# A change to a kernel

A Trainium2 kernel in Tile for eight cores. Each change is traced through the code before it is run; then its result is given, and at the end why.

## The inputs

From the reference program:

~~~python
D_MODEL = 1024
BATCH = 1
SEQ = 256
DEPTH = 1
GRID_W = 64
CTX_LEN = 256
EPS = 1e-6
RET_HEADS = 4
RET_QK_DIM = 256
RET_V_DIM = 512
RET_CHUNK = 128
ATTN_HEADS = 8
ATTN_KV_HEADS = 2
ATTN_HEAD_DIM = 128
Q_BLOCK = 128
ROPE_THETA = 10000.0
N_EXPERTS = 32
TOP_K = 4
EXPERT_FF = 1024
SWIGLU_LIMIT = 7.0
SWIGLU_ALPHA = 1.702
RET_QK_W = RET_HEADS * RET_QK_DIM
RET_V_W = RET_HEADS * RET_V_DIM
ATTN_Q_W = ATTN_HEADS * ATTN_HEAD_DIM
ATTN_KV_W = ATTN_KV_HEADS * ATTN_HEAD_DIM
IN_SIZES = (RET_QK_W, RET_QK_W, RET_V_W, RET_V_W, ATTN_Q_W, ATTN_KV_W, ATTN_KV_W, D_MODEL, D_MODEL)
IN_WIDTH = sum(IN_SIZES)
kernel_name = 'hybrid_retention_gqa_moe_diffusion_block'
_drawn_inputs = setup_float32
def setup_float32(seed: int = 0) -> dict:
    key = jax.random.key(0)
    ks = jax.random.split(key, 24)
    f32 = jnp.float32
    def nrm(k, shape, scale):
        return jax.random.normal(k, shape, f32) * scale
    base = -np.log1p(-2.0 ** (-5.0 - np.arange(RET_HEADS)))
    raw = jnp.asarray(np.log(np.expm1(base)).astype(np.float32))
    return {
        'x': nrm(ks[0], (BATCH, SEQ, D_MODEL), 1.0),
        'c': nrm(ks[1], (BATCH, D_MODEL), 1.0),
        'ctx': nrm(ks[2], (BATCH, CTX_LEN, D_MODEL), 1.0),
        'c_ctx': nrm(ks[3], (D_MODEL,), 1.0),
        'norm1': 1.0 + nrm(ks[4], (DEPTH, D_MODEL), 0.01),
        'norm2': 1.0 + nrm(ks[5], (DEPTH, D_MODEL), 0.01),
        'w_ada': nrm(ks[6], (DEPTH, D_MODEL, 6 * D_MODEL), 0.5 * D_MODEL ** -0.5),
        'b_ada': nrm(ks[7], (DEPTH, 6 * D_MODEL), 0.01),
        'w_in': nrm(ks[8], (DEPTH, D_MODEL, IN_WIDTH), D_MODEL ** -0.5),
        'ret_decay_f': raw + nrm(ks[9], (DEPTH, RET_HEADS), 0.05),
        'ret_decay_b': raw + nrm(ks[10], (DEPTH, RET_HEADS), 0.05),
        'attn_q_norm': 1.0 + nrm(ks[11], (DEPTH, ATTN_HEAD_DIM), 0.01),
        'attn_k_norm': 1.0 + nrm(ks[12], (DEPTH, ATTN_HEAD_DIM), 0.01),
        'w_ret_o': nrm(ks[13], (DEPTH, RET_V_W, D_MODEL), RET_V_W ** -0.5),
        'w_attn_o': nrm(ks[14], (DEPTH, ATTN_Q_W, D_MODEL), ATTN_Q_W ** -0.5),
        'w_out': nrm(ks[15], (DEPTH, D_MODEL, D_MODEL), D_MODEL ** -0.5),
        'w_router': nrm(ks[16], (DEPTH, D_MODEL, N_EXPERTS), D_MODEL ** -0.5),
        'b_router': nrm(ks[17], (DEPTH, N_EXPERTS), 0.01),
        'w_exp_in': nrm(ks[18], (DEPTH, N_EXPERTS, D_MODEL, 2 * EXPERT_FF), D_MODEL ** -0.5),
        'b_exp_in': nrm(ks[19], (DEPTH, N_EXPERTS, 2 * EXPERT_FF), 0.01),
        'w_exp_out': nrm(ks[20], (DEPTH, N_EXPERTS, EXPERT_FF, D_MODEL), EXPERT_FF ** -0.5),
        'b_exp_out': nrm(ks[21], (DEPTH, N_EXPERTS, D_MODEL), 0.01),
    }
def setup_float32(seed=0):
    import zlib
    import numpy as np
    out = dict(_drawn_inputs(seed))
    spreads = {}
    factors = {'norm1': 7.471,
     'norm2': 3.955,
     'b_ada': 3.001,
     'attn_q_norm': 8.0,
     'attn_k_norm': 8.0,
     'b_router': 21.897,
     'b_exp_in': 21.419,
     'b_exp_out': 64.0}
    for name, (base, spread) in spreads.items():
        noise = np.random.default_rng([zlib.crc32(name.encode()), seed]).standard_normal(out[name].shape)
        drawn = base * np.exp(spread * noise) if base else spread * noise
        out[name] = __import__('jax').numpy.asarray(drawn.astype(out[name].dtype))
    for name, factor in factors.items():
        out[name] = (out[name] * factor).astype(out[name].dtype)
    return out
def setup_inputs():
    return {k: jnp.asarray(v).astype(jnp.bfloat16) for k, v in setup_float32(0).items()}
~~~

## The kernel

This version passes the check below. Parts that the changes do not touch are left out, as marked.

~~~python
import math
import numpy as np
import ml_dtypes
import concourse.bass as bass
from concourse import mybir
BF = mybir.dt.bfloat16
F32 = mybir.dt.float32
AF = mybir.ActivationFunctionType
OP = mybir.AluOpType
AX = mybir.AxisListType
ET = mybir.EngineType
G8 = [list(range(8))]
EIGHT = ("core_a", "core_b", "hbm")
EPS = 1e-6
CAP = 64
def input_shard_spec():
    return {
        "w_exp_in": (None, EIGHT, None, None),
        "w_exp_out": (None, EIGHT, None, None),
        "b_exp_in": (None, EIGHT, None),
        "b_exp_out": (None, None, EIGHT),
        "w_ret_o": (None, None, EIGHT),
        "w_attn_o": (None, None, EIGHT),
        "w_out": (None, None, EIGHT),
        "ret_decay_f": (None, ("core_a", "core_b")),
        "ret_decay_b": (None, ("core_a", "core_b")),
    }
# ... lines 28 to 45 left out
def _rope_attn():
    k = np.arange(128)
    f = 10000.0 ** (-(k % 32) / 32.0)
    sg = np.where((k % 64) < 32, -1.0, 1.0)
    top = (k < 64)[:, None]
    r, c = np.arange(4)[None, :], np.arange(64)[None, :]
    f, sg = f[:, None], sg[:, None]
    cr = np.where(top, np.cos(f * r), 1.0); cc = np.where(top, 1.0, np.cos(f * c))
    sr = np.where(top, sg * np.sin(f * r), sg); sc = np.where(top, 1.0, np.sin(f * c))
    return np.concatenate([cr, cc, sr, sc], axis=1).astype(np.float32)
C_ID, C_P64, C_P32, C_UP, C_IO = 0, 128, 256, 384, 512
C_CR, C_SR, C_CC, C_SC, C_END = 576, 580, 584, 648, 712
def kernel(tc, ins, outs):
# ... lines 59 to 66 left out
    def evac_eng(i):
        return dve if i % 2 == 0 else act
    def copy(i, out, in_):
        if i % 2 == 0:
            dve.tensor_copy(out=out, in_=in_)
        else:
            act.copy(out=out, in_=in_)
    def affine(i, out, in_, scale, bias):
        if i % 2 == 0:
            dve.tensor_scalar(out=out, in0=in_, scalar1=scale, scalar2=bias, op0=OP.mult, op1=OP.add)
        else:
            act.activation(out=out, in_=in_, func=AF.Identity, scale=scale, bias=bias)
    def allgather(o, i, pat, stream):
        with tc.collective(replica_groups=G8, shared_outs=[o], sems=1, stream=stream) as cc:
            inc = cc.remote_dma_broadcast_einops(o, i, remote_sem=cc.sems[0], repeat=pat)
            cc.wait_inc(cc.sems[0], inc, acquire=[o])
    kp = tc.alloc_tile_pool(name="keep", bufs=1)
    wp = tc.alloc_tile_pool(name="wexp", bufs=1)
    lt = tc.alloc_tile_pool(name="late", bufs=1)
    ap_ = tc.alloc_tile_pool(name="attn", bufs=1, side="right")
    pp = tc.alloc_tile_pool(name="ps1", bufs=8, space=bass.MemoryType.PSUM)
    def ps(shape, dt=F32):
        return pp.tile(shape, dt, tag="p", name="p")
    def small(shape, name, dt=F32):
        return ap_.tile(shape, dt, name=name)
    def T(shape, name, tag, dt=F32, bufs=1):
        return ap_.tile(shape, dt, name=name, tag=tag, bufs=bufs)
    EU = [(e, u) for e in range(4) for u in range(3)]
    wt = {}
    def load_unit(e, u, pl, tag, ks=range(8), hold=False):
        if (e, u) not in wt:
            wt[e, u] = pl.tile([128, 8192], BF, name=f"w_{e}_{u}", tag=tag)
        t = wt[e, u]
        if hold:
            dve.memset(t[:, ks[0] * 1024:ks[0] * 1024 + 1], 0.0)
        if (e, u) == (3, 2):
            for n in range(2):
                for k in range(0, 8, 2):
                    sp.dma_start(out=t[:, k * 1024:(k + 2) * 1024].rearrange("p (k f) -> p k f", k=2)[:, :, n * 512:(n + 1) * 512],
                                 in_=ins["w_exp_out"][0, e, k * 128:(k + 2) * 128, n * 512:(n + 1) * 512].rearrange(
                                     "(k p) f -> p k f", p=128))
            return
        for k in ks:
            if u < 2:
                src = ins["w_exp_in"][0, e, k * 128:(k + 1) * 128, :].rearrange("p (g h f) -> p g h f", g=2, h=2)[:, :, u, :]
                sp.dma_start(out=t[:, k * 1024:(k + 1) * 1024].rearrange("p (g f) -> p g f", g=2), in_=src)
            else:
                sp.dma_start(out=t[:, k * 1024:(k + 1) * 1024], in_=ins["w_exp_out"][0, e, k * 128:(k + 1) * 128, :])
    def rsqrt(out, in_, scale):
        act.activation(out=out, in_=in_, func=AF.Ln, scale=scale, bias=epst[:])
        act.activation(out=out, in_=out, func=AF.Exp, scale=-0.5)
    def sigmoid(out, in_):
        act.activation(out=out, in_=in_, func=AF.Exp, scale=-1.0)
        act.activation(out=out, in_=out, func=AF.Ln, bias=1.0)
        act.activation(out=out, in_=out, func=AF.Exp, scale=-1.0)
# ... lines 122 to 124 left out
    cs = ap_.tile([128, 2, 8], BF, name="cs")
    dec = ap_.tile([128, 2], BF, name="dec")
    wa1 = ap_.tile([128, 8, 256], BF, name="wa1", tag="wa1")
    ba1 = ap_.tile([128, 2], BF, name="ba1")
    cst = lt.tile([128, C_END], BF, name="cst")
    xs = ap_.tile([128, 4, 1024], BF, name="xs", tag="xs")
    n1 = ap_.tile([8, 128], BF, name="n1")
# ... lines 132 to 142 left out
    epst = kp.tile([128, 1], F32, name="epst")
    lsc = small([128, 1], "lsc")
    ones_b = lt.tile([128, 128], BF, name="ones_b")
    onesf2 = lt.tile([128, 128], F32, name="onesf2")
    ones_f = onesf2[0:1, :]
    idk = kp.tile([128, 128], BF, name="idk")
    identf = lt.tile([128, 128], F32, name="identf")
    p32f = ap_.tile([128, 128], F32, name="p32f")
# ... lines 151 to 153 left out
    wz = lt.tile([128, 512], BF, name="wz")
    dve.memset(wz[:], 0.0)
    def warm(n):
        o = ps([128, 512])
        for _ in range(n):
            pe.matmul(o[:], lhsT=wz[:, 0:128], rhs=wz[:], start=True, stop=True)
# ... lines 160 to 163 left out
    D = ap_.tile([128, 4, 256], BF, name="D")
# ... lines 165 to 184 left out
    for df, db in dfb:
        act.activation(out=df[:], in_=df[:], func=AF.Exp, scale=nlg[:, 0:1], bias=lsc[:])
        act.activation(out=db[:], in_=db[:], func=AF.Exp, scale=nlg[:, 1:2], bias=lsc[:])
    pm = ps([128, 2, 2, 2])
    for m in range(2):
# ... lines 190 to 193 left out
    m1h = small([128, 2, 2], "m1h")
    dve.tensor_tensor(out=m1h[:], in0=pm[:, :, 0, :], in1=ba1[:].unsqueeze(2).broadcast_to([128, 2, 2]), op=OP.add)
    dve.tensor_tensor(out=m1[:], in0=pm[:, :, 1, :], in1=m1h[:], op=OP.add)
    m1a = small([128, 8, 4], "m1a")
    allgather(m1a[:], m1[:].rearrange("p a b -> p (a b)"), "R p f -> S p R f", "mod1")
    wv = ap_.tile([128, 8, 384], BF, name="wv", tag="wv")
    dve.memset(wv[:, 0, 0:1], 0.0)
    for kt, (df, db) in enumerate(dfb):
        dve.tensor_tensor(out=D[:, kt, :], in0=df[:], in1=db[:], op=OP.add)
    def wload(name, off, w, tile_=None, c0=0):
        t = tile_ if tile_ is not None else ap_.tile([128, 8, w], BF, name=name, tag=name)
        sp.dma_start(out=t[:, :, c0:c0 + w], in_=wi[:, bass.ds(off, w)].rearrange("(k p) f -> p k f", p=128))
        return t
    head = pid // 2
    wload("wv", 2048 + pid * 256, 256, wv, 0)
    wload("wva", 7424 + (pid // 4) * 128, 128, wv, 256)
    qkn = ap_.tile([128, 2], BF, name="qkn")
    rca = ap_.tile([128, 136], F32, name="rca")
# ... lines 212 to 221 left out
    wro = lt.tile([128, 16, 128], BF, name="wro", tag="wro")
    sp.dma_start(out=wro[:].rearrange("p (i a) f -> p i (a f)", a=2), in_=ins["w_ret_o"][0].rearrange("(i p a) f -> p i (a f)", p=128, a=2))
    wao = lt.tile([128, 8, 128], BF, name="wao", tag="wao")
    sp.dma_start(out=wao[:], in_=ins["w_attn_o"][0].rearrange("(k p) f -> p k f", p=128))
    wou = lt.tile([128, 8, 128], BF, name="wou")
    sp.dma_start(out=wou[:], in_=ins["w_out"][0].rearrange("(k p) f -> p k f", p=128))
    wr = lt.tile([128, 8, 32], BF, name="wr")
    sp.dma_start(out=wr[:], in_=ins["w_router"][0].rearrange("(k p) f -> p k f", p=128))
    brb = lt.tile([128, 32], BF, name="brb")
    sp.dma_start(out=brb[:], in_=ins["b_router"][0, :].partition_broadcast(128))
    n2 = lt.tile([8, 128], BF, name="n2")
    sp.dma_start(out=n2[:], in_=ins["norm2"][0, :].rearrange("(k p) -> k p", p=128))
    b2 = kp.tile([32, 128], BF, name="b2")
    sp.dma_start(out=b2[:], in_=ins["b_exp_out"][0])
    pool.tensor_copy(out=identf[:], in_=ident)
    pool.tensor_copy(out=idk[:], in_=ident)
    pool.tensor_copy(out=p32f[:], in_=cst[:, C_P32:C_P32 + 128])
    ss = small([128, 4], "ss")
    rs = small([128, 4], "rs")
    hT = ap_.tile([128, 8, 512], BF, name="hT", tag="hT")
    hL = ap_.tile([128, 8, 512], BF, name="hL", tag="hL")
    dg = T([128, 4, 2, 128], "dg", "sT", BF)
    def sqsum(eng, t):
        sq = T([128, 1024], "sq", "rn", BF, 2)
        if eng is act:
            act.activation(out=sq[:], in_=xs[:, t, :], func=AF.Square, accum_out=ss[:, t:t + 1])
        else:
            dve.scalar_tensor_tensor(out=sq[:], in0=xs[:, t, :], scalar=1.0, in1=xs[:, t, :], op0=OP.mult, op1=OP.mult,
                                     accum_out=ss[:, t:t + 1])
    def diag(eng, u):
        eng.tensor_scalar(out=dg[:, u, 0, :], in0=ident, scalar1=rs[:, u:u + 1], scalar2=None, op0=OP.mult)
        eng.scalar_tensor_tensor(out=dg[:, u, 1, :], in0=ident, scalar=rs[:, u:u + 1], in1=dg[:, u, 0, :],
                                 op0=OP.mult, op1=OP.subtract)
# ... lines 255 to 263 left out
    def transposes(v):
        for k2 in range(4):
            pt = pts[v, k2] = ps([128, 2, 256])
            for k in range(2):
                for t in range(2):
                    for l in range(2):
                        pe.matmul(pt[:, k, t * 128:(t + 1) * 128],
                                  lhsT=xs[:, v * 2 + t, (k2 * 2 + k) * 128:(k2 * 2 + k + 1) * 128],
                                  rhs=dg[:, v * 2 + t, l, :], start=l == 0, stop=l == 1)
# ... lines 273 to 277 left out
    dve.scalar_tensor_tensor(out=a1[:], in0=m1v[:, 8:16, :], scalar=1.0,
                             in1=n1T[:].unsqueeze(2).broadcast_to([128, 8, 2]), op0=OP.add, op1=OP.mult)
    hfs = {}
    def mod_f32(eng, v, k2):
        hf = hfs[v, k2] = T([128, 2, 256], "hf", ("hf0", "hf1", "hf2", "kan", "sg")[(v * 4 + k2) % 5])
        for kk in (k2 * 2, k2 * 2 + 1):
            src, sca, bia = pts[v, k2][:, kk % 2, :], a1[:, kk, 1 - v:2 - v], m1v[:, kk, 1 - v:2 - v]
            if eng is dve:
                dve.tensor_scalar(out=hf[:, kk % 2, :], in0=src, scalar1=sca, scalar2=bia, op0=OP.mult, op1=OP.add)
            else:
                act.activation(out=hf[:, kk % 2, :], in_=src, func=AF.Identity, scale=sca, bias=bia)
    def mod_hi(eng, v, k2):
        dst = hT[:, k2 * 2:k2 * 2 + 2, v * 256:v * 256 + 256]
        (eng.copy if eng is act else eng.tensor_copy)(out=dst, in_=hfs[v, k2][:])
    def mod_lo(eng, v, k2):
        cols = slice(v * 256, v * 256 + 256)
        eng.tensor_tensor(out=hL[:, k2 * 2:k2 * 2 + 2, cols], in0=hfs[v, k2][:], in1=hT[:, k2 * 2:k2 * 2 + 2, cols],
                          op=OP.subtract)
# ... lines 296 to 313 left out
    sA = T([128, 256], "sA", "sA")
    for dst, c0 in ((cA, 0), (sA, 68)):
        pool.tensor_tensor(out=dst[:].rearrange("p (r c) -> p r c", r=4),
                           in0=rca[:, c0:c0 + 4].unsqueeze(2).broadcast_to([128, 4, 64]),
                           in1=rca[:, c0 + 4:c0 + 68].unsqueeze(1).broadcast_to([128, 4, 64]), op=OP.mult)
    xo = lt.tile([128, 2, 128], F32, name="xo")
    dve.tensor_copy(out=xo[:], in_=xs[:, 2:4, bass.ds(pidv * 128, 128)])
    wa2 = ap_.tile([128, 8, 512], BF, name="wa2", tag="xs")
    ba2 = ap_.tile([128, 4], BF, name="ba2")
# ... lines 323 to 327 left out
    X = slice(256, 512)
    ALL = slice(0, 512)
    C = slice(0, 256)
    def proj(w, m0, cols, step=1):
        o = ps([128, 256])[:]
        for k in range(8):
            pe.matmul(o, lhsT=w[:, k, m0:m0 + 127 * step + 1:step], rhs=hT[:, k, cols], start=k == 0, stop=k == 7)
        return o
    def proj2(w, cols, o):
        for i, h in enumerate((hT, hL)):
            for k in range(8):
                pe.matmul(o, lhsT=w[:, k, :], rhs=h[:, k, cols], start=i + k == 0, stop=i + k == 8)
    v = ap_.tile([128, 4, 384], BF, name="v")
    def vproj(t, eng):
        o = ps([128, 384])
        for k in range(8):
            pe.matmul(o[:], lhsT=hT[:, k, t * 128:(t + 1) * 128], rhs=wv[:, k, :], start=k == 0, stop=k == 7)
        (eng.copy if eng is act else eng.tensor_copy)(out=v[:, t, :], in_=o[:])
    kaT = small([128, 512], "kaT")
    qaT = small([128, 256], "qaT")
    kan = T([128, 512], "kan", "kan")
    qan = T([128, 256], "qan", "qan")
    def square(o, n):
        s2 = T([128, n], "s2", "s2", F32, 1)
        act.activation(out=s2[:], in_=o[:], func=AF.Square)
        return s2
    def qknorm(s2, o, n, col, outt):
        pn = ps([128, n])
        pe.matmul(pn[:], lhsT=onesf2[:], rhs=s2[:], start=True, stop=True)
        r = T([128, n], "rn", "rn", F32, 2)
        rsqrt(r[:], pn[:], 1.0 / 128)
        dve.scalar_tensor_tensor(out=outt, in0=o[:], scalar=qkn[:, col:col + 1], in1=r[:], op0=OP.mult, op1=OP.mult)
    def rope_attn(src, dst):
        pr = ps([128, 256])
        pe.matmul(pr[:], lhsT=p32f[:], rhs=src, start=True, stop=True)
        t1 = T([128, 256], "rp1", "rp1", F32, 2)
        t2 = T([128, 256], "rp2", "rp2", F32, 2)
        pool.tensor_tensor(out=t1[:], in0=src, in1=cA[:], op=OP.mult)
        dve.tensor_tensor(out=t2[:], in0=pr[:], in1=sA[:], op=OP.mult)
        dve.tensor_tensor(out=dst, in0=t1[:], in1=t2[:], op=OP.add)
    kT = T([128, 2, 512], "kT", "kT", BF)
    qT = T([128, 2, 256], "qT", "qT", BF)
    def xproj(w, a):
        o = proj(w, a * 128, X)
        r = T([128, 256], "kr", "kr", BF, 4)
        act.copy(out=r[:], in_=o)
        return r
    def rope_ret(src, dst, a):
        pr = ps([128, 256])
        pe.matmul(pr[:], lhsT=cst[:, C_P64:C_P64 + 128], rhs=src[:], start=True, stop=True)
        t1 = T([128, 256], "rp1", "rp1", F32, 2)
        t2 = T([128, 256], "rp2", "rp2", F32, 2)
        if a == 0:
            c = cst[:, C_CR:C_CR + 4].unsqueeze(2).broadcast_to([128, 4, 64])
            s = cst[:, C_SR:C_SR + 4].unsqueeze(2).broadcast_to([128, 4, 64])
        else:
            c = cst[:, C_CC:C_CC + 64].unsqueeze(1).broadcast_to([128, 4, 64])
            s = cst[:, C_SC:C_SC + 64].unsqueeze(1).broadcast_to([128, 4, 64])
        v4 = lambda z: z.rearrange("p (r c) -> p r c", r=4)
        pool.tensor_tensor(out=v4(t1[:]), in0=v4(src[:]), in1=c, op=OP.mult)
        dve.tensor_tensor(out=v4(t2[:]), in0=v4(pr[:]), in1=s, op=OP.mult)
        dve.tensor_tensor(out=dst, in0=t1[:], in1=t2[:], op=OP.add)
    vproj(0, dve)
    vproj(1, dve)
# ... lines 392 to 397 left out
    for kt in range(2):
        df = T([128, 256], f"dg{kt}", "df", F32, 2)
        db = T([128, 256], f"dh{kt}", "db", F32, 2)
        dve.tensor_scalar(out=df[:], in0=io[:], scalar1=-128.0 * kt, scalar2=0.0, op0=OP.add, op1=OP.max)
        dve.tensor_scalar(out=db[:], in0=io[:], scalar1=-128.0 * kt, scalar2=0.0, op0=OP.add, op1=OP.min)
        dve.tensor_scalar(out=df[:], in0=df[:], scalar1=nlg[:, 0:1], scalar2=None, op0=OP.mult)
        dve.scalar_tensor_tensor(out=df[:], in0=db[:], scalar=lg[:, 1:2], in1=df[:], op0=OP.mult, op1=OP.add)
        act.activation(out=D[:, 2 + kt, :], in_=df[:], func=AF.Exp, bias=lsc[:])
    oq = ps([128, 256])
    proj2(wqa, X, oq[:])
    s2q = square(oq, 256)
    k0 = xproj(wk, 0)
    qknorm(s2k, ok, 512, 1, kan[:])
    k1 = xproj(wk, 1)
    qknorm(s2q, oq, 256, 0, qan[:])
    q0 = xproj(wq, 0)
    rope_ret(k0, kT[:, 0, 256:512], 0)
    q1 = xproj(wq, 1)
    pool.tensor_copy(out=kaT[:, 0:256], in_=kan[:, 0:256])
# ... lines 417 to 423 left out
    def gproj(a):
        o = proj(wg, a, X, 2)
        tg = T([128, 256], "tg", "rp1", F32, 2)
        sigmoid(tg[:], o)
        dve.tensor_tensor(out=sg[:, a, :], in0=tg[:], in1=o, op=OP.mult)
    sc = 128 ** -0.5
    sT = T([128, 4, 256], "sTm", "sT", BF)
    def ret_scores(kt):
        o = ps([128, 256])
        for a in range(2):
            pe.matmul(o[:], lhsT=kT[:, a, kt * 128:(kt + 1) * 128], rhs=qT[:, a, :], start=a == 0, stop=a == 1)
        dve.tensor_tensor(out=sT[:, kt, :], in0=o[:], in1=D[:, kt, :], op=OP.mult)
    def scores(qt):
        o = ps([128, 512])
        pe.matmul(o[:], lhsT=qaT[:, qt * 128:(qt + 1) * 128], rhs=kaT[:], start=True, stop=True)
        return o
    def rowmax(qt, o):
        mx = small([128, 1], f"mx{qt}")
        dve.reduce_max(out=mx[:], in_=o[:], axis=AX.X)
        dve.tensor_scalar(out=mx[:], in0=mx[:], scalar1=-sc, scalar2=None, op0=OP.mult)
        P = T([128, 512], "P", "rn", F32, 2)
        sm = small([128, 1], f"sm{qt}")
        act.activation(out=P[:], in_=o[:], func=AF.Exp, scale=sc, bias=mx[:], accum_out=sm[:])
        return P, sm
    def probs(qt, P, sm):
        dve.reciprocal(out=sm[:], in_=sm[:])
        Pb = T([128, 512], "Pb", ("df", "db")[qt], BF, 2)
        dve.tensor_scalar(out=Pb[:], in0=P[:], scalar1=sm[:], scalar2=None, op0=OP.mult)
        return Pb
    def ptrans(qt, Pb):
        pt = ps([128, 4, 128], BF)
        for kt in range(4):
            pe.transpose(pt[:, kt, :], Pb[:, kt * 128:(kt + 1) * 128], ident)
        act.copy(out=PT[:, :, qt * 128:(qt + 1) * 128], in_=pt[:])
    PT = T([128, 4, 256], "PT", "wqa", BF)
# ... lines 459 to 476 left out
    osq = ap_.tile([128, 2, 256], BF, name="osq")
    act.activation(out=osq[:], in_=oT[:], func=AF.Square)
    ptrans(1, Pb1)
    pq = ps([128, 256])
    for a in range(2):
        pe.matmul(pq[:], lhsT=ones_b[:], rhs=osq[:, a, :], start=a == 0, stop=a == 1)
    oa = ps([128, 256])
    for kt in range(4):
        pe.matmul(oa[:], lhsT=v[:, kt, 256:384], rhs=PT[:, kt, :], start=kt == 0, stop=kt == 3)
    RA = [lt.tile([128, 8, 256], BF, name=f"RA{a}", tag=f"RA{a}") for a in range(3)]
    act.copy(out=pay[:, 2, :], in_=oa[:])
    sq1 = T([1, 256], "sq1", "qan")
    dve.tensor_copy(out=sq1[:], in_=pq[0:1, :])
    load_unit(*EU[2], wp, "u2", range(6, 8), hold=True)
    load_unit(*EU[3], wp, "u3", range(0, 2))
    sqa = ap_.tile([1, 8, 256], F32, name="sqa", tag="hL")
    with tc.collective(replica_groups=G8, shared_outs=[sqa[:], RA[2][:]], sems=2, stream="sq") as cc:
        i0 = cc.remote_dma_broadcast_einops(sqa[:], sq1[:], remote_sem=cc.sems[0], repeat="R p f -> S p R f")
        i1 = cc.remote_dma_broadcast_einops(RA[2][:], pay[:, 2, :], remote_sem=cc.sems[1], repeat="R p f -> S p R f")
# ... lines 496 to 502 left out
    m2 = small([128, 4], "m2")
    dve.tensor_tensor(out=m2[:], in0=pm2[:, :, 0], in1=ba2[:], op=OP.add)
    dve.tensor_tensor(out=m2[:], in0=m2[:], in1=pm2[:, :, 1], op=OP.add)
    m2a = lt.tile([128, 8, 4], F32, name="m2a")
    pxo = ps([128, 2, 128])
    for t in range(2):
        pe.transpose(pxo[:, t, :], xo[:, t, :], identf[:])
    xoT = lt.tile([128, 256], F32, name="xoT")
# ... lines 511 to 513 left out
    base = (pidv // 2) * 2
    dve.tensor_tensor(out=sqs[:].unsqueeze(1), in0=sqa[:, bass.ds(base, 1), :], in1=sqa[:, bass.ds(base + 1, 1), :], op=OP.add)
    pb = ps([128, 256])
    pe.matmul(pb[:], lhsT=ones_f, rhs=sqs[:], start=True, stop=True)
    rr = T([128, 256], "rr", "cA")
    rsqrt(rr[:], pb[:], 1.0 / 512)
    for a in range(2):
        dve.tensor_tensor(out=pay[:, a, :], in0=og[:, a, :], in1=rr[:], op=OP.mult)
    load_unit(*EU[3], wp, "u3", range(2, 7), hold=True)
    with tc.collective(replica_groups=G8, shared_outs=[m2a[:]] + [r[:] for r in RA[:2]], sems=3, stream="ra") as cc:
        inc = [cc.remote_dma_broadcast_einops(m2a[:], m2[:], remote_sem=cc.sems[2], repeat="R p f -> S p R f")]
        inc += [cc.remote_dma_broadcast_einops(RA[a][:], pay[:, a, :], remote_sem=cc.sems[a], repeat="R p f -> S p R f")
# ... lines 526 to 529 left out
    sgr = lt.tile([128, 256], F32, name="sgr", tag="sgr")
    sga = lt.tile([128, 256], F32, name="sga")
# ... lines 532 to 534 left out
    wp2 = tc.alloc_tile_pool(name="wexp2", bufs=1, side="right", reuse_waits="tile")
    kq = tc.alloc_tile_pool(name="keep2", bufs=1, side="right", reuse_waits="tile")
    b1 = kq.tile([128, 2048], BF, name="b1")
    sel = kq.tile([128, 4, CAP], BF, name="sel")
    dve.memset(b1[:], 0.0)
    dve.memset(sel[:], 0.0)
    for e in range(4):
        dve.memset(sel[32 * e:32 * e + 1, e, :], 1.0)
        sp.dma_start(out=b1[32 * e:32 * e + 1, :], in_=ins["b_exp_in"][0, e:e + 1, :])
    pA = ps([128, 256])
    for i in range(8):
# ... lines 546 to 552 left out
    y1 = lt.tile([128, 256], F32, name="y1", tag="y1")
    y2 = lt.tile([128, 256], F32, name="y2", tag="y2")
    dve.tensor_tensor(out=y2[:], in0=pA[:], in1=sga[:], op=OP.mult)
    dve.tensor_tensor(out=y1[:], in0=pR[:], in1=sgr[:], op=OP.mult)
    yb = lt.tile([128, 256], BF, name="yb")
    dve.tensor_tensor(out=yb[:], in0=y1[:], in1=y2[:], op=OP.add)
    load_unit(*EU[3], wp, "u3", range(7, 8), hold=True)
    load_unit(*EU[4], wp2, "u4", range(0, 7))
    yA = lt.tile([128, 8, 256], BF, name="yA")
    allgather(yA[:], yb[:], "R p f -> S p R f", "y")
    m2v = m2a[:].rearrange("p r m -> p (r m)")
    sh2 = m2v[:, 8:16]
    n2T = ps([128, 8], BF)
    pe.transpose(n2T[:], n2[:], ident[0:8, 0:8])
    a2 = kp.tile([128, 8], F32, name="a2")
    dve.scalar_tensor_tensor(out=a2[:], in0=m2v[:, 16:24], scalar=1.0, in1=n2T[:], op0=OP.add, op1=OP.mult)
    gb = kp.tile([128, 2, 128], F32, name="gb")
    gcs = []
    for i, b0 in enumerate((0, 24)):
        dgm = lt.tile([128, 128], F32, name=f"dg_{i}")
        gc = lt.tile([128, 1], F32, name=f"gc_{i}")
        gcs.append(gc)
        dve.tensor_copy(out=gc[:], in_=m2v[:, bass.ds(pidv + b0, 1)])
        dve.tensor_scalar(out=dgm[:], in0=identf[:], scalar1=gc[:], scalar2=None, op0=OP.mult)
        pg = ps([128, 128])
        pe.matmul(pg[:], lhsT=onesf2[:], rhs=dgm[:], start=True, stop=True)
        act.copy(out=gb[:, i, :], in_=pg[:])
    a2own = lt.tile([128, 1], F32, name="a2own")
    dve.tensor_copy(out=a2own[:], in_=a2[:, bass.ds(pidv, 1)])
    wro_own = lt.tile([128, 32], BF, name="wro_own")
    dve.tensor_copy(out=wro_own[:], in_=wr[:, bass.ds(pidv, 1), :].rearrange("p o f -> p (o f)"))
    wrs = lt.tile([128, 32], F32, name="wrs")
    dve.tensor_scalar(out=wrs[:], in0=wro_own[:], scalar1=a2own[:], scalar2=None, op0=OP.mult)
    shb = lt.tile([128, 8, 128], BF, name="shb")
    dve.tensor_copy(out=shb[:], in_=sh2.unsqueeze(2).broadcast_to([128, 8, 128]))
    pc = ps([128, 32])
    for k in range(8):
        pe.matmul(pc[:], lhsT=shb[:, k, :], rhs=wr[:, k, :], start=k == 0, stop=k == 7)
    cvec = lt.tile([128, 32], F32, name="cvec")
    dve.tensor_tensor(out=cvec[:], in0=pc[:], in1=brb[:], op=OP.add)
    warm(5)
    pxT = ps([128, 256])
    for k in range(8):
        pe.matmul(pxT[:], lhsT=wou[:, k, :], rhs=yA[:, k, :], start=k == 0, stop=k == 7)
    x2T = lt.tile([128, 256], F32, name="x2T", tag="y1")
    sqT = lt.tile([128, 256], F32, name="sqT", tag="y2")
    dve.scalar_tensor_tensor(out=x2T[:], in0=pxT[:], scalar=gcs[0][:], in1=xoT[:], op0=OP.mult, op1=OP.add)
    act.activation(out=sqT[:], in_=x2T[:], func=AF.Square)
    px = ps([128, 2, 128])
    pl = ps([128, 2, 33])
    for t in range(2):
        for k in range(8):
            pe.matmul(px[:, t, :], lhsT=yA[:, k, t * 128:(t + 1) * 128], rhs=wou[:, k, :], start=k == 0, stop=k == 7)
        if t == 0:
            for t2 in range(2):
                pe.matmul(pl[:, t2, 0:32], lhsT=x2T[:, t2 * 128:(t2 + 1) * 128], rhs=wrs[:], start=True, stop=True)
            for t2 in range(2):
                pe.matmul(pl[:, t2, 32:33], lhsT=sqT[:, t2 * 128:(t2 + 1) * 128], rhs=onesf2[:, 0:1], start=True, stop=True)
    lp = lt.tile([128, 2, 33], F32, name="lp")
    dve.tensor_copy(out=lp[:], in_=pl[:])
    load_unit(*EU[4], wp2, "u4", range(7, 8), hold=True)
    for i in range(5, 9):
        load_unit(*EU[i], wp2, f"u{i}")
    x2 = kq.tile([128, 2, 128], F32, name="x2")
    x2b = lt.tile([128, 2, 128], BF, name="x2b")
    x2g = lt.tile([128, 2, 128], F32, name="x2g", tag="sgr")
    dve.tensor_tensor(out=x2g[:], in0=px[:], in1=gb[:, 0:1, :].broadcast_to([128, 2, 128]), op=OP.mult)
    dve.tensor_tensor(out=x2b[:], in0=x2g[:], in1=xo[:], op=OP.add)
    dve.tensor_tensor(out=x2[:], in0=x2g[:], in1=xo[:], op=OP.add)
    x2A = lt.tile([128, 8, 256], BF, name="x2A", tag="wro")
    lpA = lt.tile([128, 8, 66], F32, name="lpA", tag="wao")
    with tc.collective(replica_groups=G8, shared_outs=[x2A[:], lpA[:]], sems=2, stream="x2") as cc:
        i0 = cc.remote_dma_broadcast_einops(lpA[:], lp[:].rearrange("p t f -> p (t f)"), remote_sem=cc.sems[0],
                                            repeat="R p f -> S p R f")
        i1 = cc.remote_dma_broadcast_einops(x2A[:], x2b[:].rearrange("p t f -> p (t f)"), remote_sem=cc.sems[1],
                                            repeat="R p f -> S p R f")
        cc.wait_inc(cc.sems[0], i0, acquire=[lpA[:]])
        cc.wait_inc(cc.sems[1], i1, acquire=[x2A[:]])
    warm(13)
    lsum = lt.tile([128, 2, 33], F32, name="lsum")
    dve.reduce_sum(out=lsum[:].rearrange("p t f -> p (t f)"), in_=lpA[:].rearrange("p r f -> p f r"), axis=AX.X)
    rs2 = lt.tile([128, 2], F32, name="rs2")
    rsqrt(rs2[:], lsum[:, :, 32], 1.0 / 1024)
    x2n = lt.tile([128, 8, 2, 128], BF, name="x2n", tag="RA0")
    x2Av = x2A[:].rearrange("p r (t f) -> p r t f", t=2)
    lgt = lt.tile([128, 2, 32], F32, name="lgt")
    mask = lt.tile([128, 2, 32], BF, name="mask")
    m8 = lt.tile([128, 2, 8], F32, name="m8")
    for t in range(2):
        dve.scalar_tensor_tensor(out=lgt[:, t, :], in0=lsum[:, t, 0:32], scalar=rs2[:, t:t + 1], in1=cvec[:], op0=OP.mult,
                                 op1=OP.add)
    for t in range(2):
        dve.max(out=m8[:, t, :], in_=lgt[:, t, :])
    mo = lt.tile([128, 2, 4], BF, name="mo")
    dve.tensor_tensor(out=mo[:], in0=lgt[:, :, bass.ds(pidv * 4, 4)], in1=m8[:, :, 3:4].broadcast_to([128, 2, 4]),
                      op=OP.is_ge)
    pp_ = ps([128, 2, 4])
    up = cst[:, C_UP:C_UP + 128]
    pe.matmul(pp_[:, 0, :], lhsT=up, rhs=mo[:, 0, :], start=True, stop=True)
    pe.matmul(pp_[:, 1, :], lhsT=up, rhs=mo[:, 1, :], start=True, stop=False)
    pe.matmul(pp_[:, 1, :], lhsT=ones_b[:], rhs=mo[:, 0, :], start=False, stop=True)
    posn = lt.tile([128, 2, 4], F32, name="posn")
    dve.tensor_scalar(out=posn[:], in0=mo[:], scalar1=-4096.0, scalar2=4096.0, op0=OP.mult, op1=OP.add)
    warm(3)
    nm = lt.tile([128, 2, 2], F32, name="nm")
    e_ = lt.tile([128, 2, 32], F32, name="e_")
    dve.tensor_scalar(out=nm[:, :, 0], in0=m8[:, :, 0], scalar1=-1.0, scalar2=None, op0=OP.mult)
    dve.tensor_scalar(out=x2n[:, :, 1, :], in0=x2Av[:, :, 1, :], scalar1=rs2[:, 1:2], scalar2=None, op0=OP.mult)
    dve.tensor_tensor(out=posn[:], in0=posn[:], in1=pp_[:], op=OP.add)
    act.activation(out=x2n[:, :, 0, :], in_=x2Av[:, :, 0, :], func=AF.Copy, scale=rs2[:, 0:1])
    S = lt.tile([128, 2, 4, CAP], BF, name="S")
    SW = kq.tile([128, 2, 4, 2, CAP], BF, name="SW")
    io64 = cst[:, C_IO:C_IO + CAP].unsqueeze(1).broadcast_to([128, 4, CAP])
    for t in range(2):
        dve.tensor_tensor(out=S[:, t], in0=io64, in1=posn[:, t].unsqueeze(2).broadcast_to([128, 4, CAP]), op=OP.is_equal)
    hG = kq.tile([128, 8, 4 * CAP], BF, name="hG")
    hgp = []
    for k in range(8):
        o = ps([128, 4 * CAP])
        for t in range(2):
            pe.matmul(o[:], lhsT=x2n[:, k, t, :], rhs=S[:, t, :, :].rearrange("p e c -> p (e c)"), start=t == 0, stop=t == 1)
        affine(k, hG[:, k, :], o[:], a2[:, k:k + 1], sh2[:, k:k + 1])
    dve.tensor_tensor(out=mask[:], in0=lgt[:], in1=m8[:, :, 3:4].broadcast_to([128, 2, 32]), op=OP.is_ge)
    for t in range(2):
        act.activation(out=e_[:, t, :], in_=lgt[:, t, :], func=AF.Exp, bias=nm[:, t, 0:1])
    for t in range(2):
        dve.scalar_tensor_tensor(out=e_[:, t, :], in0=e_[:, t, :], scalar=1.0, in1=mask[:, t, :], op0=OP.mult, op1=OP.mult,
                                 accum_out=nm[:, t, 1:2])
    dve.reciprocal(out=nm[:, :, 1], in_=nm[:, :, 1])
    comb = lt.tile([128, 2, 32], F32, name="comb")
    dve.tensor_tensor(out=comb[:], in0=e_[:], in1=nm[:, :, 1:2].broadcast_to([128, 2, 32]), op=OP.mult)
    co = lt.tile([128, 2, 4], F32, name="co")
    dve.tensor_scalar(out=co[:], in0=comb[:, :, bass.ds(pidv * 4, 4)], scalar1=0.5, scalar2=None, op0=OP.mult)
    for t in range(2):
        for h in range(2):
            dve.tensor_tensor(out=SW[:, t, :, h, :], in0=S[:, t], in1=co[:, t].unsqueeze(2).broadcast_to([128, 4, CAP]),
                              op=OP.mult)
    cb = kq.tile([128, 2, 32], BF, name="cb")
    dve.tensor_copy(out=cb[:], in_=comb[:])
    SWT = kq.tile([128, 4, 256], BF, name="SWT")
    g2b = gb[:, 1:2, :].broadcast_to([128, 2, 128])
    ms.__exit__(None, None, None)
    pp.release()
    lt.release()
    mp = tc.alloc_tile_pool(name="moe", bufs=1, reuse_waits="tile")
    wp3 = tc.alloc_tile_pool(name="wexp3", bufs=1, reuse_waits="tile")
    for i in range(9, 11):
        load_unit(*EU[i], wp3, f"u{i}")
    pm_ = tc.alloc_tile_pool(name="ps2", bufs=1, space=bass.MemoryType.PSUM)
    pY = [[pm_.tile([128, 512], F32, name=f"pY{t}{n}") for n in range(2)] for t in range(2)]
    ys = [wp2.tile([128, 8, 128], BF, name=f"ys{t}", tag=("u6", "u7")[t]) for t in range(2)]
    spt = []
    def spin(c):
        for _ in range(c):
            pe.matmul(spt[0][:], lhsT=idk[:], rhs=SWT[:, 0:2, :].rearrange("p e f -> p (e f)"), start=True, stop=True)
    def ysc(t, n):
        copy(t, ys[t][:, n * 4:(n + 1) * 4, :], pY[t][n][:].rearrange("p (s f) -> p s f", s=4))
    for e in range(4):
        if e == 1:
            load_unit(3, 2, wp, "u0")
        hs = slice(e * CAP, (e + 1) * CAP)
        gl = mp.tile([128, 8, CAP], BF, name="gl", tag="gl", bufs=2)
        for u in range(2):
            w1 = wt[e, u][:].rearrange("p (k g f) -> p k g f", k=8, g=2)
            pa = pm_.tile([128, 2, 4, CAP], F32, name="pa", tag="pa", bufs=2)
            if e + u == 4:
                spt.append(pm_.tile([128, 512], F32, name="spin", tag="pa", bufs=2))
                ms = tc.manual_schedule(engines={ET.PE, ET.Activation, ET.DVE})
                ms.__enter__()
            for g in range(2):
                for f in range(4):
                    f0 = g * 1024 + (u * 4 + f) * 128
                    pe.matmul(pa[:, g, f, :], lhsT=b1[:, f0:f0 + 128], rhs=sel[:, e, :],
                              start=g + f == 0, stop=False)
            for k in range(8):
                for g in range(2):
                    for f in range(4):
                        pe.matmul(pa[:, g, f, :], lhsT=w1[:, k, g, f * 128:(f + 1) * 128], rhs=hG[:, k, hs],
                                  start=False, stop=k + g + f == 11)
            gt = mp.tile([128, 4, CAP], F32, name="gt", tag="gt", bufs=2)
            sgm = mp.tile([128, 4, CAP], F32, name="sgm", tag="sgm", bufs=2)
            ut = mp.tile([128, 4, CAP], F32, name="ut", tag="ut", bufs=2)
            dve.tensor_scalar(out=gt[:], in0=pa[:, 0], scalar1=7.0, scalar2=None, op0=OP.min)
            act.activation(out=sgm[:], in_=gt[:], func=AF.Tanh, scale=1.702 / 2)
            dve.tensor_scalar(out=ut[:], in0=pa[:, 1], scalar1=7.0, scalar2=-7.0, op0=OP.min, op1=OP.max)
            dve.scalar_tensor_tensor(out=ut[:], in0=ut[:], scalar=1.0, in1=gt[:], op0=OP.add, op1=OP.mult)
            dve.scalar_tensor_tensor(out=gl[:, u * 4:(u + 1) * 4, :], in0=sgm[:], scalar=1.0, in1=ut[:], op0=OP.add,
                                     op1=OP.mult)
            if e == 0 and u == 0:
                for e2 in range(4):
                    o = pm_.tile([128, 256], BF, name="pSW", tag="pa", bufs=2)
                    for t in range(2):
                        pe.transpose(o[:, t * 128:(t + 1) * 128], SW[:, t, e2].rearrange("p h c -> p (h c)"), idk[:])
                    copy(e2, SWT[:, e2, :], o[:])
        w2 = wt[e, 2][:].rearrange("p (k f) -> p k f", k=8)
        po = [pm_.tile([128, 512], F32, name=f"po{n}", tag=f"po{n}") for n in range(2)]
        oe = mp.tile([128, 2, 512], BF, name="oe", tag="oe", bufs=2)
        def ffo(f, n):
            for h in range(2):
                pe.matmul(po[n][h * CAP:(h + 1) * CAP, :], lhsT=gl[:, f + h, :], rhs=w2[:, f + h, n * 512:(n + 1) * 512],
                          start=f == 0, stop=f == 6)
        def scatter(n):
            for t in range(2):
                pe.matmul(pY[t][n][:], lhsT=SWT[:, e, t * 128:(t + 1) * 128], rhs=oe[:, n, :],
                          start=e == 0, stop=e == 3)
        if e < 3:
# ... lines 759 to 761 left out
            for n in range(2):
                copy(n, oe[:, n, :], po[n][:])
                scatter(n)
        else:
            for f in range(0, 8, 2):
                ffo(f, 0)
                if f < 4:
                    spin(1)
            copy(0, oe[:, 0, :], po[0][:])
            pq_ = [po[1], pm_.tile([128, 512], F32, name="po2", tag="po0")]
            for f in range(0, 8, 2):
                for q in range(2):
                    for h in range(2):
                        c0 = 512 + q * 256
                        pe.matmul(pq_[q][h * CAP:(h + 1) * CAP, 0:256], lhsT=gl[:, f + h, :], rhs=w2[:, f + h, c0:c0 + 256],
                                  start=f == 0, stop=f == 6)
                if f == 2:
# ... lines 779 to 781 left out
            for q in range(2):
                copy(q, oe[:, 1, q * 256:(q + 1) * 256], pq_[q][:, 0:256])
            for t in range(2):
                for q in range(2):
                    pe.matmul(pY[t][1][:, q * 256:(q + 1) * 256], lhsT=SWT[:, e, t * 128:(t + 1) * 128],
                              rhs=oe[:, 1, q * 256:(q + 1) * 256], start=False, stop=q == 1)
            for t in range(2):
                ysc(t, 1)
            spin(3)
        if e == 0:
            o = pm_.tile([32, 256], BF, name="pcT", tag="pa", bufs=2)
            for t in range(2):
                pe.transpose(o[:, t * 128:(t + 1) * 128], cb[:, t, :], idk[:])
            combT = mp.tile([32, 256], BF, name="combT")
            dve.tensor_copy(out=combT[:], in_=o[:])
            pb2 = pm_.tile([128, 2, 128], F32, name="pb2", tag="pa", bufs=2)
            for t in range(2):
                pe.matmul(pb2[:, t, :], lhsT=combT[:, t * 128:(t + 1) * 128], rhs=b2[:], start=True, stop=True)
            xb = mp.tile([128, 2, 128], F32, name="xb")
            dve.tensor_tensor(out=xb[:], in0=pb2[:], in1=g2b, op=OP.mult)
            dve.tensor_tensor(out=xb[:], in0=xb[:], in1=x2[:], op=OP.add)
    yr = [wp2.tile([128, 8, 128], BF, name=f"yr{t}", tag=("u4", "u5")[t]) for t in range(2)]
    fb = mp.tile([128, 2, 128], BF, name="fb")
    with tc.collective(replica_groups=G8, shared_outs=[r[:] for r in yr], sems=2, stream="fin") as cc:
        inc = [cc.remote_dma_broadcast_einops(yr[t][:], ys[t][:], remote_sem=cc.sems[t], rearrange="R p S f -> S p R f")
               for t in range(2)]
        for t in range(2):
            cc.wait_inc(cc.sems[t], inc[t], acquire=[yr[t][:]])
    fA = [wp3.tile([128, 8, 128], BF, name=f"fA{t}", tag=("u9", "u10")[t]) for t in range(2)]
    for t in range(2):
        pf = pm_.tile([128, 128], F32, name="pf", tag="pa", bufs=2)
        for r in range(8):
            pe.matmul(pf[:], lhsT=idk[:], rhs=yr[t][:, r, :], start=r == 0, stop=r == 7)
        fo = mp.tile([128, 128], F32, name="fo", tag="fo", bufs=2)
        dve.tensor_tensor(out=fo[:], in0=pf[:], in1=gb[:, 1, :], op=OP.mult)
        dve.tensor_tensor(out=fb[:, t, :], in0=fo[:], in1=xb[:, t, :], op=OP.add)
    with tc.collective(replica_groups=G8, shared_outs=[r[:] for r in fA], sems=2, stream="out") as cc:
        inc = [cc.remote_dma_broadcast_einops(fA[t][:], fb[:, t, :], remote_sem=cc.sems[t], repeat="R p f -> S p R f")
               for t in range(2)]
        for t in range(2):
            cc.wait_inc(cc.sems[t], inc[t], acquire=[fA[t][:]])
    for t in range(2):
        (sp if t == 0 else act).dma_start(out=outs[0][0, t * 128:(t + 1) * 128, :], in_=fA[t][:].rearrange("p r f -> p (r f)"))
    ms.__exit__(None, None, None)
    pm_.release()
    wp3.release()
    mp.release()
    wp.release()
    kp.release()
    kq.release()
    wp2.release()
~~~

## The check

Each version is built for the chip and then run in the instruction-level simulator with its race detector on. The run must end, and the outputs must be finite and agree with the reference within bounds. A version can fail by a data race, a semaphore race, a deadlock, NaN or inf, wrong values, a read of memory that it has not written, or a refusal by the build. The simulator fills memory that was never written with NaN and refuses most reads of bytes that still belong to an earlier tile. Tile gives a tile its slot at its first write; tiles of one tag take their slots in the order in which the code first writes them, while other ready work may be reordered; a deadlock over slots is found when the kernel is built.

## Change 1, to the kernel above

~~~diff
--- before.py
+++ after.py
@@ -633,7 +633,7 @@
     dve.reduce_sum(out=lsum[:].rearrange("p t f -> p (t f)"), in_=lpA[:].rearrange("p r f -> p f r"), axis=AX.X)
     rs2 = lt.tile([128, 2], F32, name="rs2")
     rsqrt(rs2[:], lsum[:, :, 32], 1.0 / 1024)
-    x2n = lt.tile([128, 8, 2, 128], BF, name="x2n", tag="RA0")
+    x2n = kq.tile([128, 8, 2, 128], BF, name="x2n")
     x2Av = x2A[:].rearrange("p r (t f) -> p r t f", t=2)
     lgt = lt.tile([128, 2, 32], F32, name="lgt")
     mask = lt.tile([128, 2, 32], BF, name="mask")
@@ -665,6 +665,8 @@
     io64 = cst[:, C_IO:C_IO + CAP].unsqueeze(1).broadcast_to([128, 4, CAP])
     for t in range(2):
         dve.tensor_tensor(out=S[:, t], in0=io64, in1=posn[:, t].unsqueeze(2).broadcast_to([128, 4, CAP]), op=OP.is_equal)
+    ovm = lt.tile([128, 2, 4], BF, name="ovm")
+    dve.scalar_tensor_tensor(out=ovm[:], in0=posn[:], scalar=CAP - 0.5, in1=mo[:], op0=OP.is_ge, op1=OP.mult)
     hG = kq.tile([128, 8, 4 * CAP], BF, name="hG")
     hgp = []
     for k in range(8):
@@ -672,6 +674,13 @@
         for t in range(2):
             pe.matmul(o[:], lhsT=x2n[:, k, t, :], rhs=S[:, t, :, :].rearrange("p e c -> p (e c)"), start=t == 0, stop=t == 1)
         affine(k, hG[:, k, :], o[:], a2[:, k:k + 1], sh2[:, k:k + 1])
+    pov = ps([128, 2, 4])
+    pe.matmul(pov[:].rearrange("p t e -> p (t e)"), lhsT=ones_b[:], rhs=ovm[:].rearrange("p t e -> p (t e)"), start=True, stop=True)
+    cnt = lt.tile([128, 2], F32, name="cnt")
+    dve.reduce_sum(out=cnt[:, 0:1], in_=pov[:, :, 0:1], axis=AX.XY)
+    dve.reduce_sum(out=cnt[:, 1:2], in_=pov[:, :, 1:4], axis=AX.XY)
+    cnti = kq.tile([128, 2], mybir.dt.int32, name="cnti")
+    dve.tensor_copy(out=cnti[:], in_=cnt[:])
     dve.tensor_tensor(out=mask[:], in0=lgt[:], in1=m8[:, :, 3:4].broadcast_to([128, 2, 32]), op=OP.is_ge)
     for t in range(2):
         act.activation(out=e_[:, t, :], in_=lgt[:, t, :], func=AF.Exp, bias=nm[:, t, 0:1])
@@ -687,6 +696,10 @@
         for h in range(2):
             dve.tensor_tensor(out=SW[:, t, :, h, :], in0=S[:, t], in1=co[:, t].unsqueeze(2).broadcast_to([128, 4, CAP]),
                               op=OP.mult)
+    wov = kq.tile([128, 2, 4], F32, name="wov")
+    dve.tensor_tensor(out=wov[:], in0=ovm[:], in1=co[:], op=OP.mult)
+    sh2k = kp.tile([128, 8], F32, name="sh2k")
+    dve.tensor_copy(out=sh2k[:], in_=sh2)
     cb = kq.tile([128, 2, 32], BF, name="cb")
     dve.tensor_copy(out=cb[:], in_=comb[:])
     SWT = kq.tile([128, 4, 256], BF, name="SWT")
@@ -705,9 +718,57 @@
     def spin(c):
         for _ in range(c):
             pe.matmul(spt[0][:], lhsT=idk[:], rhs=SWT[:, 0:2, :].rearrange("p e f -> p (e f)"), start=True, stop=True)
+    def overflow(es):
+        for e in es:
+            for t in range(2):
+                hf = mp.tile([128, 8, 128], BF, name="hf", tag="oe", bufs=2)
+                for k0 in (0, 4):
+                    o = pm_.tile([128, 4, 128], F32, name="ph", tag="pa", bufs=2)
+                    for k in range(4):
+                        pe.matmul(o[:, k, :], lhsT=x2n[:, k0 + k, t, :], rhs=idk[:], start=True, stop=True)
+                    for k in range(4):
+                        dve.tensor_scalar(out=hf[:, k0 + k, :], in0=o[:, k, :], scalar1=a2[:, k0 + k:k0 + k + 1],
+                                          scalar2=sh2k[:, k0 + k:k0 + k + 1], op0=OP.mult, op1=OP.add)
+                gl = mp.tile([128, 8, 128], BF, name="glo", tag="oe", bufs=2)
+                for u in range(2):
+                    w1 = wt[e, u][:].rearrange("p (k g f) -> p k g f", k=8, g=2)
+                    for f0 in (0, 2):
+                        pa = pm_.tile([128, 2, 2, 128], F32, name="pao", tag="pa", bufs=2)
+                        for g in range(2):
+                            for f in range(2):
+                                c0 = (f0 + f) * 128
+                                b0 = g * 1024 + u * 512 + c0
+                                pe.matmul(pa[:, g, f, :], lhsT=b1[:, b0:b0 + 128],
+                                          rhs=sel[:, e, :].unsqueeze(1).broadcast_to([128, 2, CAP]), start=True, stop=False)
+                                for k in range(8):
+                                    pe.matmul(pa[:, g, f, :], lhsT=w1[:, k, g, c0:c0 + 128], rhs=hf[:, k, :],
+                                              start=False, stop=k == 7)
+                        gt = mp.tile([128, 2, 128], F32, name="gto", tag="gt", bufs=2)
+                        sgm = mp.tile([128, 2, 128], F32, name="sgmo", tag="sgm", bufs=2)
+                        ut = mp.tile([128, 2, 128], F32, name="uto", tag="ut", bufs=2)
+                        glu(pa, gt, sgm, ut, gl[:, u * 4 + f0:u * 4 + f0 + 2, :])
+                w2 = wt[e, 2][:].rearrange("p (k f) -> p k f", k=8)
+                for n in range(2):
+                    o = pm_.tile([128, 512], F32, name="poo", tag="pa", bufs=2)
+                    for f in range(8):
+                        pe.matmul(o[:], lhsT=gl[:, f, :], rhs=w2[:, f, n * 512:(n + 1) * 512], start=f == 0, stop=f == 7)
+                    oe = mp.tile([128, 512], BF, name="oeo", tag="gl", bufs=2)
+                    dve.tensor_scalar(out=oe[:], in0=o[:], scalar1=wov[:, t, e:e + 1], scalar2=None, op0=OP.mult)
+                    pe.matmul(pY[t][n][:], lhsT=idk[:], rhs=oe[:], start=False, stop=False)
+    def glu(pa, gt, sgm, ut, out):
+        dve.tensor_scalar(out=gt[:], in0=pa[:, 0], scalar1=7.0, scalar2=None, op0=OP.min)
+        act.activation(out=sgm[:], in_=gt[:], func=AF.Tanh, scale=1.702 / 2)
+        dve.tensor_scalar(out=ut[:], in0=pa[:, 1], scalar1=7.0, scalar2=-7.0, op0=OP.min, op1=OP.max)
+        dve.scalar_tensor_tensor(out=ut[:], in0=ut[:], scalar=1.0, in1=gt[:], op0=OP.add, op1=OP.mult)
+        dve.scalar_tensor_tensor(out=out, in0=sgm[:], scalar=1.0, in1=ut[:], op0=OP.add, op1=OP.mult)
     def ysc(t, n):
         copy(t, ys[t][:, n * 4:(n + 1) * 4, :], pY[t][n][:].rearrange("p (s f) -> p s f", s=4))
     for e in range(4):
+        if e in (1, 3):
+            over = nc.values_load(cnti[0:1, e // 2:e // 2 + 1], engines=[ET.PE, ET.Activation, ET.DVE], min_val=0, max_val=1 << 20,
+                                  skip_runtime_bounds_check_because="a count of tokens")
+            with tc.If(over > 0, preferred_fallthrough_block=False):
+                overflow([0] if e == 1 else [1, 2, 3])
         if e == 1:
             load_unit(3, 2, wp, "u0")
         hs = slice(e * CAP, (e + 1) * CAP)
@@ -732,12 +793,7 @@
             gt = mp.tile([128, 4, CAP], F32, name="gt", tag="gt", bufs=2)
             sgm = mp.tile([128, 4, CAP], F32, name="sgm", tag="sgm", bufs=2)
             ut = mp.tile([128, 4, CAP], F32, name="ut", tag="ut", bufs=2)
-            dve.tensor_scalar(out=gt[:], in0=pa[:, 0], scalar1=7.0, scalar2=None, op0=OP.min)
-            act.activation(out=sgm[:], in_=gt[:], func=AF.Tanh, scale=1.702 / 2)
-            dve.tensor_scalar(out=ut[:], in0=pa[:, 1], scalar1=7.0, scalar2=-7.0, op0=OP.min, op1=OP.max)
-            dve.scalar_tensor_tensor(out=ut[:], in0=ut[:], scalar=1.0, in1=gt[:], op0=OP.add, op1=OP.mult)
-            dve.scalar_tensor_tensor(out=gl[:, u * 4:(u + 1) * 4, :], in0=sgm[:], scalar=1.0, in1=ut[:], op0=OP.add,
-                                     op1=OP.mult)
+            glu(pa, gt, sgm, ut, gl[:, u * 4:(u + 1) * 4, :])
             if e == 0 and u == 0:
                 for e2 in range(4):
                     o = pm_.tile([128, 256], BF, name="pSW", tag="pa", bufs=2)
~~~

### Trace

1. Hunks in order.
- `x2n` moves from `lt` tag `RA0` to a slot of its own in `kq`: 8·2·128·2 = 4096 bytes per partition.
- `ovm` (`lt`, BF) is written by DVE from `posn` and `mo`.
- `pov` (`pp` tag `p`), `cnt` (`lt`) and `cnti` (`kq`, int32) are added after the `hG` loop.
- `wov` (`kq`), `sh2k` (`kp`) and a copy of `sh2` are added.
- `overflow` and `glu` are defined. New tiles use `mp` tags `oe`, `gt`, `sgm`, `ut`, `gl` and PSUM tag `pa`; matmuls go into `pY`.
- At e = 1 and e = 3 a `values_load` and a `tc.If` are added.
- The five inline GLU lines become a call to `glu`.

2. `x2n` readers and writers. DVE writes `x2n[:, :, 1, :]` and Activation writes `x2n[:, :, 0, :]`, so both halves are written before the `hG` matmuls. The new late reader is `lhsT=x2n[:, k0 + k, t, :]`, after `lt.release()`. `kq.release()` comes at the end of the kernel, so the bytes stay owned. Lifetime is in order; the cost in space is left for step 9.

3. Does `ovm` mark exactly the dropped tokens? `posn` is 4096·(1−mo) plus the prefix from `pp_`. A chosen token at place 63 gives 63 >= 63.5, false; at place 64, true. An unchosen token gives true times mo = 0. `S` compares the same `posn` with `io64`, so a token is in `S` or in `ovm`, provided the constant holds 0..63 (partly left out: _consts). `lt` still lives at this point, and `posn` has its `pp_` add in front on DVE.

4. Count. `pov` is [128, 8] fp32 from `ones_b` and `ovm`, one matmul with start and stop. `cnt[:, 0:1]` sums columns e = 0 over both t; `cnt[:, 1:2]` sums e = 1..3. The index `e // 2` is 0 at e = 1 and 1 at e = 3, matching `[0]` and `[1, 2, 3]`. Only PSUM input per reduce is `pov`, and DVE may read PSUM. The reads precede `pp.release()`. `cnti` lies in `kq` and is written from `cnt` before the load.

5. `overflow`, shapes by hand. First trip e = 0, t = 0, k0 = 0: four matmuls write `o[:, k, :]`, 4·128·4 = 2048 bytes, one bank. Each has `start=True`; the Trainium skill's PSUM page says this clears bits over the bank but not data, and each column group is complete at once, so nothing is lost. The product with `idk` is x2n transposed, [feature, token]. `a2` and `sh2k` index k0 + k, up to 7, and both are in `kp`.
For u = 1, f0 = 2, f = 1, g = 1: c0 = 384, b0 = 1024 + 512 + 384 = 1920, ending at 2048, the end of `b1`. The bias matmul streams `sel[:, e, :]` viewed as [128, 2, 64], 128 columns against an output of 128. Groups in `pao` run one after another, each finished by `stop=k == 7` before the next `start=True`; their columns are disjoint. `gl` gets rows u·4+f0 up to 6..7. The final product is [token, 512], scaled by `wov[:, t, e:e+1]`, which carries the 0.5 of `co` needed by the (tanh + 1) form.

6. Is `pY` open when added to? `scatter` at e = 0 issues `start=e == 0`, so its bits are set before the block at e = 1. The block uses `start=False`, and the last writes at e = 3 close the groups. The skill's TensorE page gives program order for MATMUL completion, so the adds do not precede the clear.

7. Weights and tags. At e = 1 expert 0 needs u0, u1, u2; `load_unit(3, 2, wp, "u0")` follows the block and overwrites u0 only then. At e = 3 expert 1 uses u3..u5, expert 2 u6..u8, expert 3 u9, u10 and u0. `ys` takes u6 and u7, and its first printed write follows the block. Slot sizes match: `hf` and `glo` 2048 bytes against `oe` 2048; `oeo` 1024 against `gl` 1024; `gto` 1024 against `gt` 1024. `pao`, `ph` and `poo` are each one bank, so PSUM stays at 4 `pY` + 2 `po` + 2 `pa` = 8. Within a trip `hf` then `glo` hold the two `oe` slots, and the next `hf` needs only the old `hf`, whose last reader is already issued. No circle of slots appears.

8. The moved GLU: same five operations, same operands, with `out` as `gl[:, u * 4:(u + 1) * 4, :]`. The manual schedule starts at e = 3, u = 1, after the second `tc.If`, so the block is outside it. All engines in the block are PE, Activation and DVE, the three named in `values_load`.

9. Space, which step 2 left open. After `lt.release()` the live pools are `kp`, `wp`, `mp`, `wp3` on the left and `wp2`, `kq` on the right. Bytes per partition, rounded to 32:
- `wp` u0..u3: 4·16384 = 65536.
- `wp2` u4..u8: 81920. `wp3` u9, u10: 32768. Eleven units together: 180224.
- `kp` before: `epst` 32, `idk` 256, `b2` 256, `a2` 32, `gb` 1024 = 1600.
- `kq` before: `b1` 4096, `sel` 512, `x2` 1024, `hG` 4096, `SW` 2048, `cb` 128, `SWT` 2048 = 13952.
- `mp`: `gl` 2048, `gt`, `sgm`, `ut` 6144, `oe` 4096, `combT` 512, `xb` 1024, `fb` 512, `fo` 1024 = 15360.
Before: 180224 + 1600 + 13952 + 15360 = 211136.
The skill's SBUF page gives 224 KiB active less 16 KiB of descriptor scratch, about 208 KiB = 212992. The old kernel leaves 1856 bytes.

10. After the change: `x2n` 4096, `cnti` 32, `wov` 32 in `kq`, `sh2k` 32 in `kp`; 4192 more. 211136 + 4192 = 215328, which is 2336 over 212992. Can anything give it back? `x2n` left tag `RA0` in `lt`, but `RA[0]` keeps that slot at 4096 bytes, and `lt` is gone in this phase anyway. `kq` has no shared tags, so `x2n` cannot fold into another slot. Unprinted `kp` tiles could only raise the sum.

11. The earlier phase for comparison: `kp` 1632, `wp` 65536, the printed `lt` tiles 42784, `wp2` 81920, `kq` 18112 give 209984, under about 208 KiB by about 2,800. So the phase that breaks is the expert phase, at the `mp` and `wp3` pools.

12. Weighing. The arithmetic of the overflow path, the weights' lifetimes and the PSUM groups hold on the printed lines. The one fault is certain on every schedule if the 208 KiB figure is exact: the pools of the expert phase need 215328 bytes. It would be met during the build, before any instruction runs. The remaining doubt is how exactly the scratch is taken from the 224 KiB. The forecast is a refusal for lack of SBUF space.

Verdict before the run: the build refuses it (chance of passing: 27 in 100).

### Result

The version was refused by the build.

~~~text
ValueError: Not enough space for pool "wexp3" with 32 kb per partition, max_allocated=0 in MemoryType.SB. There was 29.5625 kb per partition left
Pool allocated at kernel.py:816
~~~

## Trying a fix

Steps 9 and 10 found this shortage. `wexp3` needs 32 KiB, 32768 bytes, and 29.5625 KiB, 30272, are left: 2496 short, against the 4192 added. One buffer each for `gt`, `sgm` and `ut` gives back 3072 and leaves `x2n` alive.

~~~diff
--- before.py
+++ after.py
@@ -744,7 +744,7 @@
                                     pe.matmul(pa[:, g, f, :], lhsT=w1[:, k, g, c0:c0 + 128], rhs=hf[:, k, :],
                                               start=False, stop=k == 7)
-                        gt = mp.tile([128, 2, 128], F32, name="gto", tag="gt", bufs=2)
-                        sgm = mp.tile([128, 2, 128], F32, name="sgmo", tag="sgm", bufs=2)
-                        ut = mp.tile([128, 2, 128], F32, name="uto", tag="ut", bufs=2)
+                        gt = mp.tile([128, 2, 128], F32, name="gto", tag="gt", bufs=1)
+                        sgm = mp.tile([128, 2, 128], F32, name="sgmo", tag="sgm", bufs=1)
+                        ut = mp.tile([128, 2, 128], F32, name="uto", tag="ut", bufs=1)
                         glu(pa, gt, sgm, ut, gl[:, u * 4 + f0:u * 4 + f0 + 2, :])
                 w2 = wt[e, 2][:].rearrange("p (k f) -> p k f", k=8)
@@ -791,7 +791,7 @@
                         pe.matmul(pa[:, g, f, :], lhsT=w1[:, k, g, f * 128:(f + 1) * 128], rhs=hG[:, k, hs],
                                   start=False, stop=k + g + f == 11)
-            gt = mp.tile([128, 4, CAP], F32, name="gt", tag="gt", bufs=2)
-            sgm = mp.tile([128, 4, CAP], F32, name="sgm", tag="sgm", bufs=2)
-            ut = mp.tile([128, 4, CAP], F32, name="ut", tag="ut", bufs=2)
+            gt = mp.tile([128, 4, CAP], F32, name="gt", tag="gt", bufs=1)
+            sgm = mp.tile([128, 4, CAP], F32, name="sgm", tag="sgm", bufs=1)
+            ut = mp.tile([128, 4, CAP], F32, name="ut", tag="ut", bufs=1)
             glu(pa, gt, sgm, ut, gl[:, u * 4:(u + 1) * 4, :])
             if e == 0 and u == 0:
~~~

`mp` shrinks by 3072 bytes, so 33344 are left for the 32768 of `wexp3`, a margin of 576. Each `glu` reads its three tiles to the end before the next call writes them, in code order on DVE and Activation, so one slot per tag closes no circle. The remaining risk is a fault in `values_load` or the `tc.If` blocks that the refusal hid; success is likelier. Chance of passing: 76 in 100.

The patched version passed the check.

The run confirms that the pools now fit and that no second fault shows in the check; the patched version was not run on a chip. It does not show whether the `tc.If` blocks were entered. The patch cures the shortage and keeps the whole change. It gives up double buffering: the next unit's write of `gt`, `sgm` or `ut` waits for the last read of the old tile.

## Why change 1 failed

The rule comes from the message: a pool must find its whole size free when it is placed, beside every pool still live. The Trainium skill's SBUF page gives the budget, about 208 KiB. Before the change 1696 bytes were spare in this phase, and `x2n` borrowed the slot of `RA0` in `lt`, which was released before `wexp3` was placed.

On a chip. The build refuses this version, so no program exists and nothing reaches a chip.

The trace in hindsight. The forecast was right, and steps 9 and 10 decided it. One error of 160 bytes makes two of their numbers false. Step 9, "The old kernel leaves 1856 bytes": it left 1696, since 4192 were added and 2496 are missing. Step 10, "2336 over 212992": the sum of the printed tiles is right, but the true shortage is 2496. The 160 bytes between are not in the printed tiles or lie in the limit; nothing printed tells which, and step 10 allowed for unprinted `kp` tiles. Step 10 also asked what could give the bytes back and looked at `lt` and `kq` alone; the patched version found them in `mp`. The doubt of step 12, how exactly the scratch is taken, stays open. The result confirms the phase named in step 11; of the two pools named there, `wexp3` is the one refused.

To carry over. When a tile moves from a pool released early to one kept to the end, add up in bytes every pool live in the later phase, and expect a refusal by the build when the margin is smaller than the bytes added there, unless other tiles of that phase give the difference back.
